# A change to a kernel

A Trainium2 kernel in Tile. Each change is traced through the code before it is run; then its result is given, and at the end why.

## The inputs

From the reference program:

~~~python
D_MODEL = 1024
BATCH = 1
SEQ = 512
DEPTH = 1
NSA_HEADS = 8
NSA_KV_GROUPS = 2
NSA_HEAD_DIM = 64
CMP_LEN = 32
CMP_STRIDE = 16
CMP_HIDDEN = 256
SEL_BLOCK = 64
SEL_TOPK = 16
WINDOW = 512
MLA_HEADS = 8
MLA_NOPE = 64
MLA_ROPE = 32
MLA_V = 64
MLA_Q_RANK = 384
MLA_KV_RANK = 256
ROPE_THETA = 10000.0
D_FF = 4 * D_MODEL
Q_BLOCK = 128
EPS = 1e-6
FORCE_BONUS = 1000.0
NSA_HG = NSA_HEADS // NSA_KV_GROUPS
NSA_Q_DIM = NSA_HEADS * NSA_HEAD_DIM
NSA_KV_DIM = NSA_KV_GROUPS * NSA_HEAD_DIM
IN_SPLITS = (NSA_Q_DIM, NSA_KV_DIM, NSA_KV_DIM, NSA_KV_DIM, NSA_KV_DIM, NSA_KV_DIM, NSA_KV_DIM,
             3 * NSA_HEADS, MLA_Q_RANK, MLA_KV_RANK, MLA_ROPE, D_MODEL, D_MODEL)
IN_DIM = sum(IN_SPLITS)
MIX_WIDTH = D_MODEL
M_HEADS = 4
M_HEAD_DIM = (MIX_WIDTH // 2) // M_HEADS
M_WIDTH = M_HEADS * M_HEAD_DIM
CONV_WIDTH = 4
CHUNK = 64
D_HEADS = 4
D_HEAD_DIM = (MIX_WIDTH // 2) // (2 * D_HEADS)
D_WIDTH = D_HEADS * 2 * D_HEAD_DIM
P_HEADS = 8
N_KEYS = 128
P_TOPK = 16
def setup_inputs(seed=0):
    out = dict(first_inputs(seed))
    for name, value in second_inputs(seed + 1).items():
        if name != "x":
            out[name + "_2"] = value
    return out
def setup_inputs(seed=0):
    import zlib
    import numpy as np
    out = dict(_drawn_inputs(seed))
    spreads = {}
    factors = {'b_ada': 3.286,
     'g_mix': 4.855,
     'pe_ck': 8.0,
     'w_ck1': 2.669,
     'pe_cv': 6.224,
     'g_cq': 8.0,
     'g_ckv': 8.0,
     'ada_b_2': 3.416,
     'norm1_g_2': 8.0,
     'conv_b_2': 25.184,
     'mlstm_norm_g_2': 8.0,
     'lambda_q1_2': 3.866,
     'lambda_k1_2': 3.61,
     'lambda_q2_2': 4.738,
     'lambda_k2_2': 4.072,
     'diff_norm_g_2': 8.0,
     'norm2_g_2': 8.0,
     'peer_w_query_2': 3.432,
     'peer_sub_keys_2': 3.425,
     'peer_u_2': 3.867,
     'peer_v_2': 3.453,
     'final_g_2': 8.416}
    for name, (base, spread) in spreads.items():
        noise = np.random.default_rng([zlib.crc32(name.encode()), seed]).standard_normal(out[name].shape)
        drawn = base * np.exp(spread * noise) if base else spread * noise
        out[name] = __import__('jax').numpy.asarray(drawn.astype(out[name].dtype))
    for name, factor in factors.items():
        out[name] = (out[name] * factor).astype(out[name].dtype)
    return out
~~~

## The kernel

This version passes the check below. Parts that the changes do not touch are left out, as marked.

~~~python
import math
from contextlib import ExitStack
import numpy as np
import concourse.bacc as bacc
import concourse.bass as bass
import concourse.tile as tile
from concourse import mybir
# ... lines 8 to 13 stand in the diff
OP = mybir.AluOpType
AX = mybir.AxisListType.X
PSUM = bass.MemoryType.PSUM
DRAM = bass.MemoryType.DRAM
S = 512
D = 1024
KD = D // 128
NT = S // 128
EPS = 1e-6
BIG = 1e30
def host_constants():
    f = np.float32
    c = {}
    p = np.arange(128)
    c["ident"] = np.eye(128, dtype=f)
    kk = np.arange(512) - 384
    dist = p[:, None] - kk[None, :]
    c["negd"] = np.where(dist >= 0, -dist, -BIG).astype(f)
    c["cmask"] = np.where(dist >= 0, 0.0, -BIG).astype(f)
    inv = (10000.0 ** (-np.arange(16) / 16.0)).astype(f)
    ang = np.arange(S, dtype=f)[:, None] * inv[None, :]
    cos, sin = np.cos(ang).T.astype(f), np.sin(ang).T.astype(f)
    cc = np.concatenate([cos, cos], 0)
    ss = np.concatenate([-sin, sin], 0)
    c["qtab"] = np.concatenate([np.ones((64, S), f), cc, ss], 0).astype(f)
    c["ktab"] = np.concatenate([cc, cc, ss, ss], 0).astype(f)
    sel = np.zeros((128, 128), f)
    sel[p, 64 + p % 64] = 1.0
    c["sel"] = sel
    c["bdk"] = np.concatenate([np.repeat((p[:, None] // 64 == np.arange(2)[None, :]), 32, 1),
                               np.zeros((128, 32))], 1).astype(f)
    c["bdv"] = np.repeat((p[:, None] // 32 == np.arange(4)[None, :]), 64, 1).astype(f)
    slopes = 2.0 ** -(np.arange(8) + 1.0)
    qs = np.zeros((128, 4))
# ... lines 48 to 50 left out
    c["qs"] = qs.astype(f)
    t = np.arange(S).reshape(NT, 128)
    ce = 16 * np.arange(32) + 31
    dc = t[:, :, None] - ce[None, None, :]
    nd = np.where((dc >= 0) & (np.arange(32) < 31), -dc, -BIG)
    c["cnd"] = np.broadcast_to(nd.transpose(1, 0, 2)[:, :, None, :], (128, NT, 8, 32)).reshape(128, -1).astype(f)
    sl = np.zeros((8, 32))
    for j in range(4):
        for g in range(2):
            sl[2 * j + g] = slopes[4 * g + j]
    sel4 = np.zeros((128, 4, 128), f)
    for i in range(4):
# ... lines 63 to 68 stand in the diff
def pack(c, names):
    off, parts, o = {}, [], 0
    for n in names:
        off[n] = (o, c[n].shape[1])
        parts.append(c[n])
        o += c[n].shape[1]
    return np.ascontiguousarray(np.concatenate(parts, 1)), off
# ... lines 76 to 82 stand in the diff
V2 = [("ada_b_2", 48), ("c_2", 8), ("norm1_g_2", 8), ("norm2_g_2", 8), ("conv_w_2", 32), ("conv_b_2", 8), ("mlstm_norm_g_2", 4),
      ("diff_norm_g_2", 1)]
class K:
    def __init__(self, tc, A, offs, tap):
        self.tc, self.nc, self.A, self.offs, self.tap = tc, tc.nc, A, offs, tap
        self.es = ExitStack()
        self.n = 0
    def pool(self, name, bufs=1, side=None, space=None, es=None):
        kw = {}
        if space is not None:
            kw["space"] = space
        if side is not None:
            kw["side"] = side
        if space is None or space == PSUM:
            kw["reuse_waits"] = "tile"
        return (es or self.es).enter_context(self.tc.tile_pool(name=name, bufs=bufs, **kw))
    def base(self):
# ... lines 100 to 102 left out
        self.w_es = ExitStack()
# ... lines 104 to 106 left out
        self.psum("ps1", mm=3, sc=2, tp=2, av=1)
        self.dram = self.pool("dram", 1, space=DRAM)
        self.ident = self.const.tile([128, 128], FT, name="ident")
# ... lines 110 to 118 left out
        self.ps = self.pool(name, 1, space=PSUM, es=self.psum_es)
        self.banks = banks
    def bank(self, tag="mm"):
        return self.ps.tile([128, 512], FT, name=tag, tag=tag, bufs=self.banks[tag])
    def taps(self, name, ap, shape=None):
        if name in self.tap:
            t = self.tap[name]
            self.nc.sync.dma_start(t, ap)
# ... lines 127 to 136 left out
        ps = self.bank("tp")
# ... lines 138 to 141 left out
    def split(self, view, shape=None, tag="w", pool=None, bufs=None, hi_eng="act", lo_eng="dve"):
        nc = self.nc
        pool = pool or self.wsp
        shape = shape or list(view.shape)
        kw = {} if bufs is None else {"bufs": bufs}
        hi = pool.tile(shape, FR, name=tag + "h", tag=tag + "h", **kw)
        lo = pool.tile(shape, FR, name=tag + "l", tag=tag + "l", **kw)
        self.split_to(hi, lo, view, hi_eng, lo_eng)
        return hi, lo
    def split_to(self, hi, lo, view, hi_eng="act", lo_eng="dve"):
        nc = self.nc
        if hi_eng == "act":
            nc.scalar.copy(hi, view)
        elif hi_eng == "dve":
            nc.vector.tensor_copy(hi, view)
        else:
            nc.gpsimd.tensor_copy(hi, view)
        eng = nc.vector if lo_eng == "dve" else nc.gpsimd
        eng.tensor_tensor(lo, view, hi, OP.subtract)
    def mm3(self, out, a, b, first, last):
        nc = self.nc
        nc.tensor.matmul(out, a[0], b[0], start=first, stop=False)
        nc.tensor.matmul(out, a[0], b[1], start=False, stop=False)
        nc.tensor.matmul(out, a[1], b[0], start=False, stop=last)
    def wload(self, w, c0, n, kc=KD, k0=0):
        t = self.wraw.tile([128, 8, 256], FT, name="wraw", tag="wraw")
        v = t.rearrange("p a b -> p (a b)")[:, :kc * n].rearrange("p (k n) -> p k n", k=kc)
# ... lines 169 to 181 stand in the diff
        kc = unit[0].shape[1]
        for k in range(kc):
            self.mm3(ps, (unit[0][:, k, :], unit[1][:, k, :]), (rhs[0][:, k, :], rhs[1][:, k, :]),
                     k == 0, k == kc - 1)
        return ps
    def ada(self, w, bias, ccol, part, mod, pool):
        nc = self.nc
        acc = pool.tile([128, 2048], FT, name="adacc", tag="adacc", bufs=1)
        for k in range(KD):
            t = self.wraw.tile([128, 8, 256], FT, name="wraw", tag="wraw").rearrange("p a b -> p (a b)")
# ... lines 192 to 194 left out
            else:
                nc.vector.scalar_tensor_tensor(acc, t, ccol[:, k:k + 1], acc, op0=OP.mult, op1=OP.add)
        ps = self.bank("tp")
# ... lines 198 to 200 left out
        nc.vector.tensor_tensor(mod[:, part * 16:(part + 1) * 16], ps[:, :16],
                                bias[:, part * 16:(part + 1) * 16], OP.add)
    def rinv(self, ps, n, pool, name):
        nc = self.nc
        r = pool.tile([128, 512], FT, name=name, tag="rinv")
        nc.scalar.activation(r, ps, AF.Sqrt, bias=self.eps, scale=1.0 / n)
# ... lines 207 to 213 left out
        nc.tensor.matmul(ps, self.ones, sq, start=first, stop=last)
# ... lines 215 to 225 left out
def softmax_head(kk, pool, lhsT, rhs, T, bias, scale, sums):
    nc = kk.nc
    n = (T + 1) * 128
    sc = kk.bank("sc")
# ... lines 230 to 256 left out
def block1(kk, stop=None):
    nc, A, tc = kk.nc, kk.A, kk.tc
    ph = ExitStack()
    v1 = kk.vecs(V1, "v1")
    kk.v2 = kk.vecs(V2, "v2")
# ... lines 262 to 270 left out
        xr = xp.tile([128, NT, D], FT, name="xr")
# ... lines 272 to 285 left out
    onT = tuple(ao.tile([128, 4, S], FR, name="on" + n) for n in "hl")
    C = consts(ao, "consts2")
# ... lines 288 to 293 left out
    with ExitStack() as es:
        cp = kk.pool("cmp", 1, es=es)
        raw = kk.wload(win, 512, 256)
# ... lines 297 to 351 left out
    kz, vr = {}, {}
    for nm, c0 in (("s", 768), ("w", 1024)):
        raw = kk.wload(win, c0, 256)
        u = kk.wunit(raw[:, :, 0:128])
        ps = kk.projT(u, h)
# ... lines 357 to 362 left out
        ps = kk.projT(u, h)
        vt = npool.tile([128, S], FT, name="vt", tag="sneg", bufs=3)
        nc.scalar.copy(vt, ps)
        ps = kk.bank("tp")
        for t in range(NT):
            nc.tensor.transpose(ps[:, t * 128:(t + 1) * 128], vt[:, t * 128:(t + 1) * 128], kk.ident)
        v = npool.tile([128, NT, 128], FT, name="vr" + nm)
        nc.vector.tensor_copy(v, ps.rearrange("p (t n) -> p t n", t=NT))
        vr[nm] = v
    qp = []
# ... lines 373 to 385 left out
    raw = kk.wload(win, 1280, 128)
    ps = kk.projT(kk.wunit(raw), h)
    gT = npool.tile([32, S], FT, name="gT")
    nc.scalar.activation(gT, ps[:32, :], AF.Sigmoid)
    ps = kk.bank("tp")
# ... lines 391 to 395 left out
    for T in range(NT):
        q0 = T * 128
        o = npool.tile([128, S], FT, name="o", tag="o", bufs=2)
        sc = kk.bank("sc")
# ... lines 400 to 460 left out
    with ExitStack() as es:
# ... lines 462 to 467 left out
        for i in range(5):
# ... lines 469 to 471 left out
            raw, o = units[i]
# ... lines 473 to 481 left out
        ps = kk.projT(kk.wunit(wkr), h)
        kt = cp.tile([128, S], FT, name="kt", tag="sq", bufs=2)
        nc.vector.tensor_tensor(kt, ps, C["ktab"], OP.mult)
        ps = kk.bank("mm")
        nc.tensor.matmul(ps, C["sel"], kt, start=True, stop=True)
        nc.scalar.copy(krot[64:128, :], ps[64:128, :])
        for a, (lo, hi, g, n) in enumerate(((0, 3, v1["g_cq"], 384), (3, 5, v1["g_ckv"], 256))):
# ... lines 489 to 492 left out
        raw = kk.wload(A["w_uv"], 0, 512, kc=2)
        u = kk.wsp.tile([128, 8, 128], FR, name="wh", tag="wh").rearrange("p a b -> p (a b)").rearrange(
            "p (k n) -> p k n", k=2)
        l = kk.wsp.tile([128, 8, 128], FR, name="wl", tag="wl").rearrange("p a b -> p (a b)").rearrange(
            "p (k n) -> p k n", k=2)
# ... lines 498 to 520 left out
        ps = kk.projT(kk.wunit(e), (cT[0][:, 0:3, :], cT[1][:, 0:3, :]))
        qm = ap_.tile([128, S], FT, name="qm", tag="qm", bufs=2)
        nc.vector.tensor_tensor(qm, ps, C["qtab"], OP.mult)
        u = kk.wsp.tile([128, 8, 128], FR, name="wh", tag="wh")[:, :2, :64]
        l = kk.wsp.tile([128, 8, 128], FR, name="wl", tag="wl")[:, :2, :64]
        kk.split_to(u, l, rk[:, :, (i % 4) * 64:(i % 4) * 64 + 64])
        ps = kk.bank("mm")
# ... lines 528 to 534 left out
        for T in range(NT):
# ... lines 536 to 548 left out
    for T in range(NT):
        out_T(kk, o[:, T, :], omT, T, ap_)
    gd = [kk.dram.tile([128, KD, S], FT, name=f"gd{i}") for i in range(2)]
# ... lines 552 to 583 left out
    kk.x_es = ExitStack()
    kk.xp = kk.pool("x1", 1, side="right", es=kk.x_es)
# ... lines 586 to 601 left out
    with ExitStack() as es:
        fp = kk.pool("mlp", 1, es=es)
        for q in range(4):
            r = tuple(fp.tile([128, KD, S], FR, name="r" + n, tag="r" + n, bufs=2) for n in "hl")
            for c in range(0, 1024, 256):
                raw = kk.wload(A["w_fc1"], q * 1024 + c, 256)
# ... lines 608 to 615 left out
            for c in range(0, D, 256):
                raw = kk.wload(A["w_fc2"], c, 256, k0=q * 8)
# ... lines 618 to 631 left out
def block2(kk):
    nc, A = kk.nc, kk.A
# ... lines 634 to 638 left out
    pb = kk.pool("b2", 1, es=ph)
    C = {}
    t = pb.tile(list(A["consts3"].shape), FT, name="consts3")
    nc.sync.dma_start(t, A["consts3"])
    C = {n: t[:, o:o + w] for n, (o, w) in kk.offs["consts3"].items()}
    with ExitStack() as es:
        np_ = kk.pool("n2", 1, es=es)
        sc = np_.tile([128, KD], FT, name="siluc")
# ... lines 647 to 662 left out
    ge = kk.pool("mgate", 1, es=ge_es)
# ... lines 664 to 671 left out
    wh = kk.wsp.tile([128, 8, 128], FR, name="wh", tag="wh")[:, :, :64]
    wl = kk.wsp.tile([128, 8, 128], FR, name="wl", tag="wl")[:, :, :64]
    kk.split_to(wh, wl, gw)
    ps = kk.bank("mm")
    for k in range(KD):
        kk.mm3(ps[:64, :], (wh[:, k, :], wl[:, k, :]), (h[0][:, k, :], h[1][:, k, :]), k == 0, k == KD - 1)
    g4 = lambda name: ge.tile([4, S], FT, name=name)
# ... lines 679 to 682 left out
    nc.scalar.activation(ax, ax, AF.Exp, scale=-1.0)
# ... lines 684 to 690 left out
    for T in range(NT):
        sl = slice(T * 128, T * 128 + 128)
        last = slice(T * 128 + 127, T * 128 + 128)
# ... lines 694 to 703 left out
    nc.scalar.activation(em, em, AF.Exp, scale=-1.0)
    ps = kk.bank("tp")
    pairs = [(j, T) for T in range(NT) for j in range(T + 1)]
    for i, (j, T) in enumerate(pairs):
        nc.tensor.transpose(ps[:, i * 4:i * 4 + 4], bt[:, T, j * 128:(j + 1) * 128], kk.ident[:4, :4])
    for T in range(NT):
# ... lines 710 to 715 left out
        ps = kk.projT(kk.wunit(c0), h)
# ... lines 717 to 727 left out
    for c in range(4):
        raw = kk.wload(win, c * 256, 256)
# ... lines 730 to 732 left out
    def rows(c0, dst):
        for c in range(2):
            raw = kk.wload(win, c0 + c * 256, 256)
# ... lines 736 to 745 left out
    for c in range(2):
        raw = kk.wload(win, 1536 + c * 256, 256)
# ... lines 748 to 753 left out
    for hd in range(4):
# ... lines 755 to 762 left out
        for j in range(NT):
            n = S - j * 128
            W = ma.tile([128, S], FT, name="W", tag="W", bufs=2)
            for T in range(j, NT):
                i = pairs.index((j, T))
                src = cd[:, T, :] if T == j else cc[:, T * 128:(T + 1) * 128]
                nc.scalar.activation(W[:, T * 128:(T + 1) * 128], src, AF.Exp, bias=gc[:, i * 4 + hd:i * 4 + hd + 1],
                                     scale=-1.0)
            sc = kk.bank("sc")
# ... lines 772 to 792 left out
    def head_norm(o, g, scale, mul, k0):
        ss = pb.tile([128, NT * 4], FT, name="hss", tag="hss", bufs=2)
        junk = pb.tile([128, 128], FT, name="junk", tag="junk", bufs=2)
        for T in range(NT):
            for i in range(4):
                nc.scalar.activation(junk, o[:, T, i, :], AF.Square, accum_out=ss[:, T * 4 + i:T * 4 + i + 1])
        nc.scalar.activation(ss, ss, AF.Sqrt, bias=kk.eps, scale=1.0 / 128)
# ... lines 800 to 815 left out
    with ExitStack() as es:
# ... lines 817 to 822 left out
        for i in range(2):
            nc.vector.scalar_tensor_tensor(lj, lv[:, 2 * i, :], 1.0, lv[:, 2 * i + 1, :], op0=OP.mult, op1=OP.mult,
                                           accum_out=lam[:, i:i + 1])
# ... lines 826 to 829 left out
        for w, c0 in (("q", 2056), ("k", 2568)):
            for c in range(2):
                raw = kk.wload(win, c0 + c * 256, 256)
# ... lines 833 to 848 left out
        for i in range(4):
            av = kk.bank("av")
            for T in range(NT):
# ... lines 852 to 858 left out
                nc.vector.scalar_tensor_tensor(Pm[0][:, :n], Pm[1][:, :n], sm[:, 1:2], Pm[0][:, :n],
                                               op0=OP.mult, op1=OP.add)
# ... lines 861 to 864 left out
            nc.scalar.copy(od[:, :, i, :], av.rearrange("p (t n) -> p t n", t=NT))
        kk.taps("od", od.rearrange("p a b c -> p (a b c)"))
        head_norm(od, v2["diff_norm_g_2"], 1.0 - (0.8 - 0.6), None, 4)
    with ExitStack() as es:
        np_ = kk.pool("n3", 1, es=es)
        ssq = kk.bank("sc")
        for c in range(0, D, 256):
            raw = kk.wload(A["w_out_2"], c, 256)
            for j in range(2):
                i = c // 128 + j
                ps = kk.projT(kk.wunit(raw[:, :, j * 128:(j + 1) * 128]), oT)
                nc.vector.scalar_tensor_tensor(x1[:, i, :], ps, mod[:, 16 + i:17 + i], x1[:, i, :],
                                               op0=OP.mult, op1=OP.add)
                kk.sumsq(ssq, x1[:, i, :], i, i == 0, i == KD - 1, np_)
        kk.taps("x4T", x1)
        kk.norm_mod(x1, v2["norm2_g_2"], mod[:, 24:32], mod[:, 32:40], ssq, h, np_)
    ph.close()
    for i in (0, 1):
# ... lines 883 to 889 stand in the diff
    mod = kk.mod2
    x1 = kk.x1
    kk.psum("ps3", mm=2, g=2, tr=2, act=2)
    u_view = A["peer_u_2"].rearrange("(i j) d -> j i d", j=128)
    v_view = A["peer_v_2"].rearrange("(i j) d -> j i d", j=128)
    gd = kk.dram.tile([128, NE, ND * 128], FT, name="gd_p")
    xrd = kk.dram.tile([128, NT, D], FT, name="xrd")
    gad = kk.dram.tile([128, NE, ND * 128], FT, name="gad")
    with ExitStack() as es:
        tp_ = kk.pool("xrow", 2, es=es)
        for t in range(NT):
            xs = tp_.tile([128, D], FT, name="xs", tag="xs")
            for q in range(2):
                ps = kk.bank("g")
                for k in range(4):
                    nc.tensor.transpose(ps[:, k * 128:(k + 1) * 128], x1[:, q * 4 + k, t * 128:(t + 1) * 128], kk.ident)
# ... lines 906 to 929 stand in the diff
        nc.scalar.dma_start(sk, A["peer_sub_keys_2"].rearrange("h p n k -> n (h p) k"))
        for c in range(8):
            raw = kk.wload(A["peer_w_query_2"], c * 256, 256)
            for j in range(2):
                i = 2 * c + j
# ... lines 935 to 1002 stand in the diff
        nc.scalar.activation(g, g, AF.Exp)
        sm = tk.tile([128, 8], FT, name="gsm", tag="gsm", bufs=1)
# ... lines 1005 to 1126 stand in the diff
    nc.scalar.dma_start(fg, A["final_g_2"][None, :].to_broadcast([128, D]))
    for q in range(2):
        ps = kk.bank("act")
        for k in range(4):
            nc.tensor.matmul(ps[:, k * 128:(k + 1) * 128], mod[:, 40 + q * 4 + k:41 + q * 4 + k].to_broadcast([128, 128]),
                             kk.ident, start=True, stop=True)
        nc.scalar.copy(g2[:, q * 512:(q + 1) * 512], ps)
    for t in range(NT):
        xr = fp.tile([128, D], FT, name="xr", tag="xr", bufs=2)
        nc.scalar.dma_start(xr, xrd[:, t, :])
        y = fp.tile([128, D], FT, name="fy", tag="fy", bufs=2)
        for q in range(2):
            sl = slice(q * 512, (q + 1) * 512)
            src = gacc[t][:, sl] if t < NG else accs[t - NG][q]
            nc.vector.tensor_tensor(y[:, sl], src, g2[:, sl], OP.mult)
        nc.vector.tensor_tensor(y, y, xr, OP.add)
        sq = fp.tile([128, D], FT, name="fsq", tag="fsq", bufs=1)
        ss = fp.tile([128, 1], FT, name="fss", tag="fss", bufs=2)
        nc.scalar.activation(sq, y, AF.Square, accum_out=ss)
        nc.scalar.activation(ss, ss, AF.Sqrt, bias=kk.eps, scale=1.0 / D)
        nc.vector.reciprocal(ss, ss)
# ... lines 1148 to 1154 stand in the diff
peer_sub_keys_2 peer_u_2 peer_v_2 final_g_2""".split()
FLAT = ("c", "c_2", "pe_ck", "pe_cv", "conv_w_2")
def kernel(**inputs):
    arrays, offs = {}, {}
    for n in INPUTS:
        a = np.asarray(inputs[n])
        if n in FLAT:
            a = a.reshape(-1)
        elif a.ndim > 1:
            a = a[0]
        arrays[n] = np.ascontiguousarray(a)
    hc = host_constants()
    for i, names in enumerate((C0, C1, C2, C3, C4)):
        arrays[f"consts{i}"], offs[f"consts{i}"] = pack(hc, names)
    nc = bacc.Bacc("TRN2", target_bir_lowering=False, num_devices=1)
    A = {n: nc.dram_tensor(f"in_{n}", a.shape, mybir.dt.from_np(a.dtype), kind="ExternalInput").ap()
         for n, a in arrays.items()}
    out = nc.dram_tensor("out", (S, D), FT, kind="ExternalOutput").ap()
    with tile.TileContext(nc) as tc:
        kk = K(tc, A, offs, {})
# ... lines 1175 to 1179 left out
    r = run_bass_kernel_spmd(nc, [{f"in_{n}": a for n, a in arrays.items()}], core_ids=[0])
    return np.asarray(r.results[0]["out"]).reshape(1, S, D)
~~~

## The check

Each version is built for the chip and then run in the instruction-level simulator with its race detector on. The run must end, and the outputs must be finite and agree with the reference within bounds. A version can fail by a data race, a semaphore race, a deadlock, NaN or inf, wrong values, a read of memory that it has not written, or a refusal by the build. The simulator fills memory that was never written with NaN and refuses most reads of bytes that still belong to an earlier tile. Tile gives a tile its slot at its first write; tiles of one tag take their slots in the order in which the code first writes them, while other ready work may be reordered; a deadlock over slots is found when the kernel is built.

## Change 1, to the kernel above

~~~diff
--- before.py
+++ after.py
@@ -8,6 +8,7 @@
 from concourse.bass_utils import run_bass_kernel_spmd
 FT = mybir.dt.float32
 FR = mybir.dt.float32r
+BF = mybir.dt.bfloat16
 I32 = mybir.dt.int32
 U32 = mybir.dt.uint32
 AF = mybir.ActivationFunctionType
@@ -63,6 +64,9 @@
         sel4[i, i] = 1.0
     c["sel4"] = sel4.reshape(128, 512)
     c["tdiag"] = np.where(p[:, None] <= p[None, :], 0.0, BIG).astype(f)
+    st = np.cumsum([0] + [16 // (i + 1) for i in range(15)])
+    c["st"] = np.broadcast_to(st.astype(f)[None, :], (128, 16))
+    c["dst"] = np.broadcast_to(np.diff(st, prepend=0).astype(f)[None, :], (128, 16))
     c["iota"] = np.broadcast_to(p.astype(f)[None, :], (128, 128))
     c["csl"] = np.broadcast_to(sl.reshape(1, 256), (128, 256)).astype(f)
     return c
@@ -76,7 +80,7 @@
 C0 = ["ident"]
 C1 = ["negd", "bdk", "bdv", "qs", "cnd", "csl"]
 C2 = ["cmask", "qtab", "ktab", "sel"]
-C4 = ["iota"]
+C4 = ["iota", "st", "dst"]
 C3 = ["cmask", "sel4", "tdiag"]
 V1 = [("b_ada", 48), ("c", 8), ("g_mix", 8), ("g_mlp", 8), ("g_final", 8), ("g_cq", 3), ("g_ckv", 2),
       ("pe_ck", 16), ("pe_cv", 16)]
@@ -169,13 +173,13 @@
         src = w[k0 * 128:(k0 + kc) * 128, c0:c0 + n].rearrange("(k p) n -> p k n", p=128)
         self.nc.sync.dma_start(v, src)
         return v
-    def wunit(self, view):
+    def wunit(self, view, lo_eng="dve"):
         kc = view.shape[1]
         hi = self.wsp.tile([128, 8, 128], FR, name="wh", tag="wh")[:, :kc, :]
         lo = self.wsp.tile([128, 8, 128], FR, name="wl", tag="wl")[:, :kc, :]
         def sh(t):
             return t if len(view.shape) == 3 else t.rearrange("p k (a b) -> p k a b", a=view.shape[2])
-        self.split_to(sh(hi), sh(lo), view)
+        self.split_to(sh(hi), sh(lo), view, lo_eng=lo_eng)
         return hi, lo
     def projT(self, unit, rhs, tag="mm"):
         ps = self.bank(tag)
@@ -883,7 +887,8 @@
         kk.taps("h2" + "hl"[i], h[i].bitcast(FT))
 NG = 1
 ND = NT - NG
-NPRE = 24
+BOUND = 16
+NPRE = 40
 NE = 128
 def peer(kk, out):
     nc, A, h = kk.nc, kk.A, kk.h
@@ -906,24 +911,23 @@
                 nc.vector.tensor_copy(xs[:, q * 512:(q + 1) * 512], ps)
             nc.scalar.dma_start(xrd[:, t, :], xs)
     kk.x_es.close()
-    pers = ExitStack()
-    pp = kk.pool("pers", 1, es=pers, side="right")
-    h2r = [pp.tile([128, D], FT, name=f"h2r{t}") for t in range(NG)]
+    pp = kk.pool("pers", 1, side="right")
     widx = [pp.tile([128, 128], I32, name=f"widx{t}") for t in range(NG)]
     wg = [pp.tile([128, 128], FT, name=f"wg{t}") for t in range(NG)]
-    for t in range(NG):
-        for q in range(2):
-            pa, pb = kk.bank("tr"), kk.bank("tr")
-            for a, p in ((0, pa), (1, pb)):
-                for k in range(4):
-                    nc.tensor.transpose(p[:, k * 128:(k + 1) * 128],
-                                        h[a].bitcast(FT)[:, q * 4 + k, t * 128:(t + 1) * 128], kk.ident)
-            sl = h2r[t][:, q * 512:(q + 1) * 512]
-            nc.scalar.copy(sl, pa)
-            nc.vector.tensor_tensor(sl, sl, pb, OP.add)
-    sp_es = ExitStack()
-    sp = kk.pool("scores", 1, es=sp_es, side="right")
-    s = sp.tile([128, NT, 16, 128], FT, name="s")
+    tk_es = ExitStack()
+    tk = kk.pool("topk", 1, es=tk_es, side="right")
+    c4 = tk.tile(list(A["consts4"].shape), FT, name="c4")
+    nc.sync.dma_start(c4, A["consts4"])
+    C = {n: c4[:, o:o + w] for n, (o, w) in kk.offs["consts4"].items()}
+    iota = C["iota"]
+    sv = [tk.tile([128, 16, 16], FT, name=f"sv{t}") for t in range(NT)]
+    si = [tk.tile([128, 16, 16], U32, name=f"si{t}") for t in range(NT)]
+    def top16(vals, idx, x, scratch):
+        nc.vector.max(vals[:, 0:8], x)
+        nc.vector.max_index(idx[:, 0:8], vals[:, 0:8], x)
+        nc.vector.match_replace(scratch, vals[:, 0:8], x, -3e38)
+        nc.vector.max(vals[:, 8:16], scratch)
+        nc.vector.max_index(idx[:, 8:16], vals[:, 8:16], scratch)
     with ExitStack() as es:
         qp = kk.pool("query", 1, es=es)
         sk = qp.tile([128, 16, 128], FT, name="sk")
@@ -935,68 +939,99 @@
                 ps = kk.bank("tr")
                 nc.tensor.transpose(ps[:, :128], sk[:, i, :], kk.ident)
                 skT = qp.tile([128, 128], FT, name="skT", tag="skT", bufs=2)
-                nc.vector.tensor_copy(skT, ps[:, :128])
-                ps = kk.projT(kk.wunit(raw[:, :, j * 128:(j + 1) * 128]), h)
+                nc.scalar.copy(skT, ps[:, :128])
+                ps = kk.projT(kk.wunit(raw[:, :, j * 128:(j + 1) * 128], lo_eng="pool"), h)
                 qT = qp.tile([128, S], FT, name="qT", tag="qT", bufs=2)
                 nc.scalar.copy(qT, ps)
                 ps = kk.bank("g")
                 for t in range(NT):
                     nc.tensor.matmul(ps[:, t * 128:(t + 1) * 128], qT[:, t * 128:(t + 1) * 128], skT,
                                      start=True, stop=True)
-                nc.vector.tensor_copy(s[:, :, i, :], ps.rearrange("p (t n) -> p t n", t=NT))
+                s = qp.tile([128, S], FT, name="s", tag="s", bufs=3)
+                nc.scalar.copy(s, ps)
+                for t in range(NT):
+                    sc = qp.tile([128, 128], FT, name="s2", tag="s2", bufs=2)
+                    top16(sv[t][:, i, :], si[t][:, i, :], s[:, t * 128:(t + 1) * 128], sc)
     kk.w_es.close()
     up = kk.pool("up", 1)
-    gel = {}
-    def u_tile(j, spill):
+    def u_load(j):
         raw = up.tile([128, D], FT, name="ur", tag="ur", bufs=3)
         nc.sync.dma_start(raw, u_view[j])
-        hi = up.tile([128, KD, 128], FR, name="uh", tag="uh", bufs=2)
-        lo = up.tile([128, KD, 128], FR, name="ul", tag="ul", bufs=2)
-        for q in range(2):
-            ps = kk.bank("tr")
-            for k in range(4):
-                nc.tensor.transpose(ps[:, k * 128:(k + 1) * 128], raw[:, (q * 4 + k) * 128:(q * 4 + k + 1) * 128],
-                                    kk.ident)
-            v = ps.rearrange("p (k n) -> p k n", k=4)
-            kk.split_to(hi[:, q * 4:q * 4 + 4, :], lo[:, q * 4:q * 4 + 4, :], v)
-        ps = kk.bank("act")[:, :ND * 128]
-        for k in range(KD):
-            kk.mm3(ps, (hi[:, k, :], lo[:, k, :]), (h[0][:, k, NG * 128:], h[1][:, k, NG * 128:]), k == 0, k == KD - 1)
+        return raw
+    def u_pair():
+        return (up.tile([128, KD, 128], FR, name="uh", tag="uh", bufs=2),
+                up.tile([128, KD, 128], FR, name="ul", tag="ul", bufs=2))
+    def u_trans(raw, u, q):
+        ps = kk.bank("tr")
+        for k in range(4):
+            nc.tensor.transpose(ps[:, k * 128:(k + 1) * 128], raw[:, (q * 4 + k) * 128:(q * 4 + k + 1) * 128],
+                                kk.ident)
+        kk.split_to(u[0][:, q * 4:q * 4 + 4, :], u[1][:, q * 4:q * 4 + 4, :], ps.rearrange("p (k n) -> p k n", k=4))
+    def u_mm(ps, u, q):
+        for k in range(q * 4, q * 4 + 4):
+            kk.mm3(ps, (u[0][:, k, :], u[1][:, k, :]), (h[0][:, k, NG * 128:], h[1][:, k, NG * 128:]),
+                   k == 0, k == KD - 1)
+    def u_gelu(ps):
         ga = up.tile([128, ND * 128], FT, name="ga", tag="ga", bufs=3)
         nc.scalar.activation(ga, ps, AF.Gelu)
-        if spill:
-            nc.scalar.dma_start(gad[:, j, :], ga)
         return ga
-    tk_es = ExitStack()
-    tk = kk.pool("topk", 1, es=tk_es)
-    iota = tk.tile([128, 128], FT, name="iota")
-    nc.sync.dma_start(iota, A["consts4"])
-    st_es = ExitStack()
-    stp = kk.pool("stage", 1, es=st_es)
-    def top16(vals, idx, x, scratch):
-        nc.vector.max(vals[:, 0:8], x)
-        nc.vector.max_index(idx[:, 0:8], vals[:, 0:8], x)
-        nc.vector.match_replace(scratch, vals[:, 0:8], x, -3e38)
-        nc.vector.max(vals[:, 8:16], scratch)
-        nc.vector.max_index(idx[:, 8:16], vals[:, 8:16], scratch)
+    pre = [i * NE // NPRE for i in range(NPRE)]
+    staged, last = [], [False]
+    def u_stream():
+        raw = {i: u_load(pre[i]) for i in range(2)}
+        us, act, his, los = {}, None, None, None
+        for i in range(-1, NPRE + 1):
+            for sub in range(4):
+                t = None
+                if sub % 2 == 1 and staged and (sub == 1 or last[0]):
+                    nc.sync.dma_start(*staged.pop(0))
+                if sub % 2 == 0 and i + 1 < NPRE:
+                    if sub == 0:
+                        us[i + 1] = u_pair()
+                        if i + 3 < NPRE + 1 and i + 2 >= 2:
+                            raw[i + 2] = u_load(pre[i + 2])
+                    q = sub // 2
+                    t = (kk.bank("tr"), us[i + 1][0][:, q * 4:q * 4 + 4, :], us[i + 1][1][:, q * 4:q * 4 + 4, :])
+                    for k in range(4):
+                        nc.tensor.transpose(t[0][:, k * 128:(k + 1) * 128],
+                                            raw[i + 1][:, (q * 4 + k) * 128:(q * 4 + k + 1) * 128], kk.ident)
+                if sub == 0 and act is not None:
+                    nc.scalar.dma_start(gad[:, pre[i - 1], :], u_gelu(act))
+                    act = None
+                if 0 <= i < NPRE:
+                    if sub == 0:
+                        act = kk.bank("act")[:, :ND * 128]
+                    for k in (2 * sub, 2 * sub + 1):
+                        kk.mm3(act, (us[i][0][:, k, :], us[i][1][:, k, :]),
+                               (h[0][:, k, NG * 128:], h[1][:, k, NG * 128:]), k == 0, k == KD - 1)
+                if los is not None:
+                    v = los[0].rearrange("p (k n) -> p k n", k=4)
+                    nc.vector.tensor_tensor(los[2], v, los[1], OP.subtract)
+                if his is not None:
+                    nc.scalar.copy(his[1], his[0].rearrange("p (k n) -> p k n", k=4))
+                los, his = his, t
+                yield
+    stp = kk.pool("stage", 1, es=tk_es, side="right")
     def route(T):
-        sv = tk.tile([128, 16, 16], FT, name="sv", tag="sv", bufs=1)
-        si = tk.tile([128, 16, 16], U32, name="si", tag="si", bufs=1)
-        for i in range(16):
-            sc = tk.tile([128, 128], FT, name="s2", tag="s2", bufs=2)
-            top16(sv[:, i, :], si[:, i, :], s[:, T, i, :], sc)
         sif = tk.tile([128, 16, 16], FT, name="sif", tag="sif", bufs=1)
-        nc.vector.tensor_copy(sif, si)
-        cand = tk.tile([128, 8, 16, 16], FT, name="cand", tag="cand", bufs=1)
-        sv2 = sv.rearrange("p (h a) k -> p a h k", a=2)
+        nc.vector.tensor_copy(sif, si[T])
+        cand = tk.tile([128, 8, 50], FT, name="cand", tag="cand", bufs=1)
+        sv2 = sv[T].rearrange("p (h a) k -> p a h k", a=2)
         si2 = sif.rearrange("p (h a) k -> p a h k", a=2)
-        nc.vector.tensor_tensor(cand, sv2[:, 0, :, :, None].to_broadcast([128, 8, 16, 16]),
-                                sv2[:, 1, :, None, :].to_broadcast([128, 8, 16, 16]), OP.add)
+        o = 0
+        for lo, hi, n in ((0, 1, 16), (1, 2, 8), (2, 3, 5), (3, 4, 4), (4, 5, 3), (5, 8, 2), (8, 16, 1)):
+            m = hi - lo
+            nc.vector.tensor_tensor(cand[:, :, o:o + m * n].rearrange("p h (a b) -> p h a b", a=m),
+                                    sv2[:, 0, :, lo:hi, None].to_broadcast([128, 8, m, n]),
+                                    sv2[:, 1, :, None, 0:n].to_broadcast([128, 8, m, n]), OP.add)
+            o += m * n
+            yield
         fv = tk.tile([128, 8, 16], FT, name="fv", tag="fv", bufs=1)
         fp = tk.tile([128, 8, 16], U32, name="fp", tag="fp", bufs=1)
         for i in range(8):
-            sc = tk.tile([128, 256], FT, name="c2", tag="c2", bufs=2)
-            top16(fv[:, i, :], fp[:, i, :], cand[:, i].rearrange("p a b -> p (a b)"), sc)
+            sc = tk.tile([128, 50], FT, name="c2", tag="c2", bufs=2)
+            top16(fv[:, i, :], fp[:, i, :], cand[:, i, :], sc)
+            yield
         res = tk.tile([128, 3, 128], FT, name="res", tag="res", bufs=1)
         g = res[:, 2, :].rearrange("p (h k) -> p h k", h=8)
         nc.vector.tensor_tensor(g, fv, fv[:, :, 0:1].to_broadcast([128, 8, 16]), OP.subtract)
@@ -1005,122 +1040,227 @@
         nc.vector.tensor_reduce(sm, g, AX, OP.add)
         nc.vector.reciprocal(sm, sm)
         nc.vector.tensor_tensor(g, g, sm[:, :, None].to_broadcast([128, 8, 16]), OP.mult)
-        for a in range(2):
-            pi = tk.tile([128, 8, 16], U32, name="pi", tag="pi", bufs=1)
-            if a == 0:
-                nc.vector.tensor_scalar(pi, fp, 4, None, op0=OP.logical_shift_right)
-            else:
-                nc.vector.tensor_scalar(pi, fp, 15, None, op0=OP.bitwise_and)
-            pf = tk.tile([128, 128], FT, name="pf", tag="pf", bufs=1)
-            nc.vector.tensor_copy(pf, pi.rearrange("p h k -> p (h k)"))
-            oh = tk.tile([128, 128, 16], FT, name="oh", tag="oh", bufs=1)
-            nc.vector.tensor_tensor(oh, iota[:, None, 0:16].to_broadcast([128, 128, 16]),
-                                    pf[:, :, None].to_broadcast([128, 128, 16]), OP.is_equal)
-            o4 = oh.rearrange("p (h k) c -> p h k c", h=8)
-            nc.vector.tensor_tensor(o4, o4, si2[:, a, :, None, :].to_broadcast([128, 8, 16, 16]), OP.mult)
-            nc.vector.tensor_reduce(res[:, a, :], oh, AX, OP.add)
-        return res
-    def scatter(T, res):
+        pf = tk.tile([128, 128], FT, name="pf", tag="pf", bufs=1)
+        nc.vector.tensor_copy(pf, fp.rearrange("p h k -> p (h k)"))
+        yield
+        ge = tk.tile([128, 128, 16], BF, name="ge", tag="ge", bufs=1)
+        tm = tk.tile([128, 128, 16], BF, name="tm", tag="tm", bufs=1)
+        pb = pf[:, :, None].to_broadcast([128, 128, 16])
+        nc.vector.tensor_tensor(ge, pb, C["st"][:, None, :].to_broadcast([128, 128, 16]), OP.is_ge)
+        yield
+        di = tk.tile([128, 8, 16], FT, name="di", tag="di", bufs=1)
+        nc.vector.tensor_copy(di[:, :, 0:1], si2[:, 0, :, 0:1])
+        yield
+        nc.vector.tensor_tensor(di[:, :, 1:], si2[:, 0, :, 1:], si2[:, 0, :, 0:15], OP.subtract)
+        yield
+        nc.gpsimd.tensor_tensor(tm, ge, C["dst"][:, None, :].to_broadcast([128, 128, 16]), OP.mult)
+        yield
+        yield from (None,) * 3
+        ss = tk.tile([128, 128], FT, name="ss", tag="ss", bufs=1)
+        nc.vector.tensor_reduce(ss, tm, AX, OP.add)
+        yield
+        nc.vector.tensor_tensor(pf, pf, ss, OP.subtract)
+        yield
+        g4 = ge.rearrange("p (h k) c -> p h k c", h=8)
+        nc.gpsimd.tensor_tensor(g4, g4, di[:, :, None, :].to_broadcast([128, 8, 16, 16]), OP.mult)
+        yield
+        yield from (None,) * 3
+        nc.vector.tensor_reduce(res[:, 0, :], ge, AX, OP.add)
+        yield
+        nc.vector.tensor_tensor(tm, iota[:, None, 0:16].to_broadcast([128, 128, 16]), pb, OP.is_equal)
+        yield
+        t4 = tm.rearrange("p (h k) c -> p h k c", h=8)
+        nc.gpsimd.tensor_tensor(t4, t4, si2[:, 1, :, None, :].to_broadcast([128, 8, 16, 16]), OP.mult)
+        yield
+        yield from (None,) * 3
+        nc.vector.tensor_reduce(res[:, 1, :], tm, AX, OP.add)
+        yield
+        routed[T] = res
+    def scatter(T):
+        res = routed[T]
         ps = kk.bank("g")
         for a in range(3):
             nc.tensor.transpose(ps[:, a * 128:(a + 1) * 128], res[:, a, :], kk.ident)
         rT = tk.tile([128, 3, 128], FT, name="rT", tag="rT", bufs=2)
         nc.scalar.copy(rT, ps[:, :384].rearrange("p (a n) -> p a n", a=3))
-        stg = stp.tile([128, 128, 128], FT, name="stg", tag="stg", bufs=1)
-        for t4 in range(32):
-            ps = kk.bank("g")
-            for q in range(4):
-                t = t4 * 4 + q
-                a = tk.tile([128, 128], FT, name="oa", tag="oa", bufs=3)
-                b = tk.tile([128, 128], FT, name="ob", tag="ob", bufs=3)
-                nc.vector.tensor_scalar(a, iota, rT[:, 0, t:t + 1], rT[:, 2, t:t + 1], op0=OP.is_equal, op1=OP.mult)
-                nc.gpsimd.tensor_scalar(b, iota, rT[:, 1, t:t + 1], None, op0=OP.is_equal)
-                nc.tensor.matmul(ps[:, q * 128:(q + 1) * 128], a, b, start=True, stop=True)
-            nc.scalar.copy(stg[:, :, t4 * 4:t4 * 4 + 4].rearrange("p j t -> p t j"),
-                           ps.rearrange("p (t j) -> p t j", t=4))
-        for q in range(4):
-            nc.scalar.dma_start(gd[:, q * 32:(q + 1) * 32, (T - NG) * 128:(T - NG + 1) * 128],
-                                stg[:, q * 32:(q + 1) * 32, :])
-    for T in range(NT):
-        res = route(T)
-        if T < NG:
+        stg = [stp.tile([128, 64, 128], FT, name="stg", tag="stg", bufs=3) for _ in range(2)]
+        ab, bank = {}, {}
+        for step in range(35):
+            g = step
+            if g < 32:
+                ab[g] = [tk.tile([128, 4, 128], FT, name="o" + "ij"[a], tag="o" + "ij"[a], bufs=3) for a in range(2)]
+                for a in range(2):
+                    nc.vector.tensor_tensor(ab[g][a], iota[:, None, :].to_broadcast([128, 4, 128]),
+                                            rT[:, a, g * 4:g * 4 + 4, None].to_broadcast([128, 4, 128]), OP.is_equal)
+            g = step - 1
+            if 0 <= g < 32:
+                for q in range(4):
+                    nc.scalar.activation(ab[g][0][:, q, :], ab[g][0][:, q, :], AF.Copy,
+                                         scale=rT[:, 2, g * 4 + q:g * 4 + q + 1])
+            g = step - 2
+            if 0 <= g < 32:
+                bank[g] = kk.bank("g")
+                for q in range(4):
+                    nc.tensor.matmul(bank[g][:, q * 128:(q + 1) * 128], ab[g][0][:, q, :], ab[g][1][:, q, :],
+                                     start=True, stop=True)
+            g = step - 3
+            if 0 <= g < 32:
+                pv = bank[g].rearrange("p (t j) -> p t j", t=4)
+                for q in range(2):
+                    nc.scalar.copy(stg[q][:, :, g * 4:g * 4 + 4].rearrange("p j t -> p t j"),
+                                   pv[:, :, q * 64:(q + 1) * 64])
+            yield
+        for q in range(8):
+            staged.append((gd[:, q * 16:(q + 1) * 16, (T - NG) * 128:(T - NG + 1) * 128],
+                           stg[q // 4][:, (q % 4) * 16:(q % 4) * 16 + 16, :]))
+    routed = {}
+    order = list(range(NG, NT)) + list(range(NG))
+    fill = u_stream()
+    def advance(gen, n=1):
+        for _ in range(n):
+            if next(gen, 0) == 0:
+                return False
+        return True
+    man = kk.tc.manual_schedule()
+    man.__enter__()
+    first = route(order[0])
+    while advance(first, 2):
+        advance(fill)
+    for a, T in enumerate(order):
+        nxt = route(order[a + 1]) if a + 1 < NT else iter(())
+        if T >= NG:
+            for n, _ in enumerate(scatter(T)):
+                advance(fill)
+                advance(nxt, 2)
+            last[0] = a == ND - 1
+            while advance(nxt, 3):
+                advance(fill)
+            advance(fill, BOUND)
+        else:
             e = tk.tile([128, 128], FT, name="ef", tag="ef", bufs=1)
-            nc.vector.scalar_tensor_tensor(e, res[:, 0, :], 128.0, res[:, 1, :], op0=OP.mult, op1=OP.add)
+            nc.vector.scalar_tensor_tensor(e, routed[T][:, 0, :], 128.0, routed[T][:, 1, :], op0=OP.mult, op1=OP.add)
             nc.vector.tensor_copy(widx[T], e)
-            nc.vector.tensor_copy(wg[T], res[:, 2, :])
+            nc.vector.tensor_copy(wg[T], routed[T][:, 2, :])
             kk.taps("widx", e)
-            kk.taps("wg", res[:, 2, :])
-        else:
-            scatter(T, res)
-    for j in range(NPRE):
-        u_tile(j, True)
-    st_es.close()
+            kk.taps("wg", routed[T][:, 2, :])
+    while advance(fill):
+        pass
+    for x in staged:
+        nc.sync.dma_start(*x)
     tk_es.close()
-    sp_es.close()
+    gp = kk.pool("gat", 1, side="right")
+    h2r = [gp.tile([128, D], FT, name=f"h2r{t}") for t in range(NG)]
+    gacc = [gp.tile([128, D], FT, name=f"gacc{t}") for t in range(NG)]
+    for t in range(NG):
+        for q in range(2):
+            pa, pb = kk.bank("tr"), kk.bank("tr")
+            for a, p in ((0, pa), (1, pb)):
+                for k in range(4):
+                    nc.tensor.transpose(p[:, k * 128:(k + 1) * 128],
+                                        h[a].bitcast(FT)[:, q * 4 + k, t * 128:(t + 1) * 128], kk.ident)
+            sl = h2r[t][:, q * 512:(q + 1) * 512]
+            nc.scalar.copy(sl, pa)
+            nc.vector.tensor_tensor(sl, sl, pb, OP.add)
     kk.psum("ps4", acc=2 * ND, tr=1, act=1)
     accs = [[kk.ps.tile([128, 512], FT, name=f"acc{t}{q}") for q in range(2)] for t in range(ND)]
     vp = kk.pool("vp", 1)
-    gr = []
-    if NG:
-        gp = kk.pool("gat", 1)
-    def v_tile(j, ga):
-        raw = vp.tile([128, D], FT, name="vr", tag="vr", bufs=3)
-        nc.sync.dma_start(raw, v_view[j])
-        vh = vp.tile([128, D], FR, name="vh", tag="vh", bufs=2)
-        vl = vp.tile([128, D], FR, name="vl", tag="vl", bufs=2)
-        kk.split_to(vh, vl, raw, lo_eng="pool")
-        gt = vp.tile([128, ND * 128], FT, name="gt", tag="gt", bufs=3)
-        nc.sync.dma_start(gt, gd[:, j, :])
-        nc.vector.tensor_tensor(gt, gt, ga, OP.mult)
-        wh = vp.tile([128, ND * 128], FR, name="wgh", tag="wgh", bufs=2)
-        wl = vp.tile([128, ND * 128], FR, name="wgl", tag="wgl", bufs=2)
-        kk.split_to(wh, wl, gt)
-        for t in range(ND):
+    gact = [gp.tile([128, 128], FT, name=f"gact{t}") for t in range(NG)]
+    junk = gp.tile([128, D], FT, name="gjunk")
+    AHEAD = 5
+    def g_load(t, tab, k):
+        r = gp.tile([128, D], FT, name="gr", tag="gr", bufs=AHEAD + 1)
+        nc.gpsimd.indirect_dma_start(out=r, out_offset=None, in_=A[tab],
+                                     in_offset=bass.IndirectOffsetOnAxis(ap=widx[t][:, k:k + 1], axis=0))
+        return r
+    def g_use(t, tab, k, r):
+        if tab == "peer_u_2":
+            nc.vector.scalar_tensor_tensor(junk, r, 1.0, h2r[t], op0=OP.mult, op1=OP.mult,
+                                           accum_out=gact[t][:, k:k + 1])
+            return
+        if k == 0:
+            nc.scalar.activation(gact[t], gact[t], AF.Gelu)
+            nc.vector.tensor_tensor(wg[t], wg[t], gact[t], OP.mult)
+            nc.vector.tensor_scalar(gacc[t], r, wg[t][:, 0:1], None, op0=OP.mult)
+        else:
+            nc.vector.scalar_tensor_tensor(gacc[t], r, wg[t][:, k:k + 1], gacc[t], op0=OP.mult, op1=OP.add)
+    gsteps = [(t, tab, k) for t in range(NG) for tab in ("peer_u_2", "peer_v_2") for k in range(128)]
+    grows = {}
+    def gather_upto(done, upto):
+        for i in range(done, upto):
+            for a in range(i, min(len(gsteps), i + AHEAD + 1)):
+                if a not in grows:
+                    grows[a] = g_load(*gsteps[a])
+            g_use(*gsteps[i], grows[i])
+        return max(done, upto)
+    uraw, us, gas, vraw, vs, gts, ws = {}, {}, {}, {}, {}, {}, {}
+    fresh = [j for j in range(NE) if j not in pre]
+    def load_u(it):
+        if it < NE and it not in pre:
+            uraw[it] = u_load(it)
+    def load_v(it):
+        if it < NE:
+            vraw[it] = vp.tile([128, D], FT, name="vr", tag="vr", bufs=3)
+            nc.sync.dma_start(vraw[it], v_view[it])
+            gts[it] = vp.tile([128, ND * 128], FT, name="gt", tag="gt", bufs=4)
+            nc.sync.dma_start(gts[it], gd[:, it, :])
+            if it in pre:
+                gas[it] = up.tile([128, ND * 128], FT, name="ga", tag="ga", bufs=3)
+                nc.sync.dma_start(gas[it], gad[:, it, :])
+    def v_split(it):
+        if it < NE:
+            vs[it] = (vp.tile([128, D], FR, name="vh", tag="vh", bufs=2), vp.tile([128, D], FR, name="vl", tag="vl", bufs=2))
+            kk.split_to(*vs[it], vraw[it], lo_eng="pool")
+    def weights(it):
+        g = gts[it]
+        nc.vector.tensor_tensor(g, g, gas[it], OP.mult)
+        ws[it] = (vp.tile([128, ND * 128], FR, name="wgh", tag="wgh", bufs=3),
+                  vp.tile([128, ND * 128], FR, name="wgl", tag="wgl", bufs=3))
+        kk.split_to(*ws[it], g, hi_eng="dve")
+    def v_mm(it, t):
+        if 0 <= it < NE:
             sl = slice(t * 128, (t + 1) * 128)
             for q in range(2):
-                kk.mm3(accs[t][q], (wh[:, sl], wl[:, sl]), (vh[:, q * 512:(q + 1) * 512], vl[:, q * 512:(q + 1) * 512]),
-                       j == 0, j == NE - 1)
-    def gathered(t):
-        act = gp.tile([128, 128], FT, name="gact", tag="gact", bufs=1)
-        junk = gp.tile([128, D], FT, name="gjunk", tag="gjunk", bufs=1)
-        steps = []
-        def one_u(k):
-            r = gp.tile([128, D], FT, name="gr", tag="gr", bufs=6)
-            nc.gpsimd.indirect_dma_start(out=r, out_offset=None, in_=A["peer_u_2"],
-                                         in_offset=bass.IndirectOffsetOnAxis(ap=widx[t][:, k:k + 1], axis=0))
-            nc.vector.scalar_tensor_tensor(junk, r, 1.0, h2r[t], op0=OP.mult, op1=OP.mult,
-                                           accum_out=act[:, k:k + 1])
-        def mid():
-            nc.scalar.activation(act, act, AF.Gelu)
-            nc.vector.tensor_tensor(wg[t], wg[t], act, OP.mult)
-        def one_v(k):
-            r = gp.tile([128, D], FT, name="gr", tag="gr", bufs=6)
-            nc.gpsimd.indirect_dma_start(out=r, out_offset=None, in_=A["peer_v_2"],
-                                         in_offset=bass.IndirectOffsetOnAxis(ap=widx[t][:, k:k + 1], axis=0))
-            if k == 0:
-                nc.vector.tensor_scalar(gacc[t], r, wg[t][:, 0:1], None, op0=OP.mult)
+                kk.mm3(accs[t][q], (ws[it][0][:, sl], ws[it][1][:, sl]),
+                       (vs[it][0][:, q * 512:(q + 1) * 512], vs[it][1][:, q * 512:(q + 1) * 512]),
+                       it == 0, it == NE - 1)
+    LAG = 2
+    done = 0
+    if True:
+        for it in range(3):
+            load_u(it)
+        load_v(0)
+        load_v(1)
+        nxt = [j for j in fresh]
+        def trans(it, q):
+            if it < NE and it not in pre:
+                if q == 0:
+                    us[it] = u_pair()
+                u_trans(uraw[it], us[it], q)
+        trans(0, 0)
+        trans(0, 1)
+        for it in range(NE + LAG):
+            load_u(it + 3)
+            load_v(it + 2)
+            v_mm(it - LAG, 0)
+            trans(it + 1, 0)
+            if 1 <= it <= NE:
+                weights(it - 1)
+            ps = None
+            if it < NE and it not in pre:
+                ps = kk.bank("act")[:, :ND * 128]
+                u_mm(ps, us[it], 0)
             else:
-                nc.vector.scalar_tensor_tensor(gacc[t], r, wg[t][:, k:k + 1], gacc[t], op0=OP.mult, op1=OP.add)
-        for k in range(128):
-            steps.append(lambda k=k: one_u(k))
-        steps.append(mid)
-        for k in range(128):
-            steps.append(lambda k=k: one_v(k))
-        return steps
-    gacc = [pp.tile([128, D], FT, name=f"gacc{t}") for t in range(NG)]
-    steps = [x for t in range(NG) for x in gathered(t)]
-    done = 0
-    for j in range(NE):
-        if j < NPRE:
-            ga = up.tile([128, ND * 128], FT, name="ga", tag="ga", bufs=3)
-            nc.sync.dma_start(ga, gad[:, j, :])
-        else:
-            ga = u_tile(j, False)
-        v_tile(j, ga)
-        upto = min(len(steps), (j + 1) * len(steps) // (NE - 6) + 1)
-        for x in steps[done:upto]:
-            x()
-        done = upto
+                v_mm(it - LAG, 1)
+            trans(it + 1, 1)
+            if ps is not None:
+                u_mm(ps, us[it], 1)
+                gas[it] = u_gelu(ps)
+            for t in range(1 if ps is not None else 2, ND):
+                v_mm(it - LAG, t)
+            if 1 <= it:
+                v_split(it - 1)
+            done = gather_upto(done, min(len(gsteps), (it + 1) * len(gsteps) // (NE - 6) + 1))
+    man.__exit__(None, None, None)
     fp = kk.pool("fin", 1)
     g2 = fp.tile([128, D], FT, name="g2")
     fg = fp.tile([128, D], FT, name="fg")
@@ -1148,7 +1288,6 @@
         nc.vector.scalar_tensor_tensor(y, y, ss, fg, op0=OP.mult, op1=OP.mult)
         nc.sync.dma_start(out[t * 128:(t + 1) * 128, :], y)
     kk.psum_es.close()
-    pers.close()
 INPUTS = """x c w_ada b_ada g_mix w_in pe_ck w_ck1 w_ck2 pe_cv w_cv1 w_cv2 g_cq w_uq g_ckv w_uk w_uv w_o_nsa w_o_mla
 w_out g_mlp w_fc1 w_fc2 g_final c_2 ada_w_2 ada_b_2 norm1_g_2 w_in_2 conv_w_2 conv_b_2 mlstm_gate_b_2
 mlstm_norm_g_2 lambda_q1_2 lambda_k1_2 lambda_q2_2 lambda_k2_2 diff_norm_g_2 w_out_2 norm2_g_2 peer_w_query_2
~~~

### Trace

1. The diff in order.
   - Adds `BF` and the constants `st` and `dst`, both packed into `consts4`.
   - `wunit` gains `lo_eng`; `NPRE` goes from 24 to 40; `BOUND = 16` is new.
   - `pers` holds only `widx` and `wg`. `topk` moves to the right side, and `sv`/`si` are filled during the query projection.
   - `u_tile` becomes `u_stream` plus helpers (tags ur, uh, ul, ga; banks tr, act).
   - `route` uses 50 candidates and bf16 one-hots; `scatter` is a pipeline (tags oi, oj, stg; bank g).
   - `manual_schedule()` surrounds routing and the expert loop.
   - The expert loop is skewed (vr, vh, vl, gt, wgh, wgl, acc banks), and gathers run ahead on gr.

2. Candidates. Do 50 of 256 sums suffice? A pair (i,j) is beaten or tied by the (i+1)(j+1) pairs that dominate it, so only products up to 16 matter. The row lengths are 16,8,5,4,3,2,2,2 and eight ones, which total 50. The slices end at o = 16,24,29,33,36,42,50. `st` is 0,16,24,29,33,36,38,40,42,...,49, which has sixteen entries and matches those starts.

3. Decode. For fp = 30, `ge` is one for rows 0..3, and `dst` sums to 0+16+8+5 = 29, so the column is 1. `di` telescopes to si2[0][3]. Is bf16 exact here? `dst` is at most 16, the differences lie within ±127, and indices are at most 127, all exact. The reduces write fp32 `ss` and `res`. `pb` is a view of `pf`, so the later is_equal reads the column after `pf` has been reduced. `di[:, :, 0:1]` is written before `di` is used.

4. Engine legality. The new GpSimd products read and write SBUF only. `lo_eng="pool"` in `wunit` reads `raw` from wraw in SBUF. `u_trans` and `los` subtract from PSUM on VectorE with one PSUM input. The Copy activation takes a [128,1] scale, which the Trainium skill's "ScalarE: Activation LUTs" describes as a pointer operand.

5. `u_stream`. At i=-1, sub 0 transposes raw[0] q0; its hi is written in sub 1 and its lo in sub 2. Then q1 is transposed in sub 2, hi in sub 3, lo in sub 0 of i=0. The products for k=4,5 come in sub 2 of i=0, after that lo. At i=1 us[2] is first written in sub 1, after the last read of us[0] in i=0. A tr bank is freed two subs later, in time for its next turn. At i=37 raw[39] is loaded. At i=40 the last gelu spills pre[39]. The act bank is consumed before the next is begun.

6. Generators. `route` yields 36 times, so the first one takes 18 fills. A scatter runs 35 steps and advances the next route by 70, so that route completes. Scatter(T) reads `res` before its first yield, ahead of the next route's writes. The `while advance(nxt, 3)` loop then adds no fill. The fill has 42·4 = 168 steps: 18+35+16 = 69, then 120, then 155, so it is not exhausted before the third scatter ends.

7. Does stg (three slots, two taken per T) starve? T=1 takes slots 0 and 1 and queues eight DMAs. `advance(fill, 16)` contains exactly four sub 1 positions, so four pops occur, precisely the four that read stg[0]. T=2 takes slot 2 and then slot 0. The other four pops fall inside the 35 fills of scatter(2), freeing slot 1. T=3 takes slot 1 and, after the next four pops, slot 2. This closes with no surplus.

8. Scatter stages. Step s writes ab[s], scales ab[s-1], multiplies ab[s-2], and copies bank[s-3]. Three oi/oj buffers suffice because ab[s-3] was consumed at step s-1. Two g banks suffice because bank[s-4] was copied at step s-1. The last trips 32, 33, 34 drain it. Output row i and column j keep the layout of `gd`.

9. Space while stage is open, in bytes. topk: 640 + 8192 + 1024 + 1600 + 1024 + 448 + 1536 + 32 + 512 + 8192 + 1024 + 3072 + 12288 + 512 = 40096. stage: 98304. up: 12288+16384+4608 = 33280. h: 32768. pers: 1024. The sum is 205472 against about 208 KiB (per the Trainium skill's "SBUF — State Buffer"). It fits if the omitted base tiles are small. The later phase (up 33, h 32, vp 43, gat 37, fin 28 KB) is smaller.

10. Main loop, uraw. At `it`, `load_u(it+3)` leaves it+1, it+2, it+3 live: three of three. gt holds it-1..it+2: four of four. For ga, it=4 loads gas[6] while gas[3] is held and gas[1], gas[2] are consumed; there is space. wgh/wgl hold it-2 and it-1 of three. vh/vl hold one while `v_split(it-1)` writes the second. gr has six slots and six loads outstanding.

11. vr, three slots. At it=1 `load_v(3)` is written while vraw[0], [1], [2] are held, and `v_split(0)` comes only at the end of it=1. Is that a cycle? The sync queue would wait for the ACT and Pool reads of vraw[0]. Before those reads come `v_mm(-1)`, which does nothing, trans(2) with uraw[2] loaded earlier, weights(0) with gts[0] and gas[0] loaded earlier, and u_mm(1) with its gelu. None reads what a DMA behind vr[3] loads. In a middle trip, it=60, vr[62] waits for split(59); that split's predecessors need uraw[61], gts[59] and vraw[59], all issued earlier. Engines progressing in their own orders therefore likely have no cycle. If the manual mode allocates in one global written order, this would be refused; the printed lines do not settle that.

12. PE and PSUM. ps4 uses 6+1+1 = 8 banks. With one tr bank, each half is split before the next transpose. With one act bank, gelu follows both u_mm halves before the next trip. `v_mm` covers t 0,1,2 once each whether or not the trip is fresh, start at it=0 and stop at 127; its ws and vs were written a trip earlier. The trips 128 and 129 drain, and `v_split(128)` is guarded.

13. Gathers. 256 steps are reached by it=121. The k=0 peer_v step applies gelu after all 128 columns of `gact` are written. `h2r` is filled from `h` before use, and `gacc` stays in an open pool through the final loop. DRAM tiles gd and gad are written and read under the same names, so Tile orders them.

14. Weighing. Arithmetic, decode and lifetimes hold. The riskiest new access is the vr load at it=1, which outruns its three slots in written order; it likely closes because `kk.split_to(*vs[it], vraw[it], lo_eng="pool")` reads nothing queued behind that load. The stg reuse is closed by `advance(fill, BOUND)`. The forecast is a pass, with a slot deadlock at build the main residual risk.

Verdict before the run: it passes the check (chance of passing: 70 in 100).

### Result

The version deadlocked.

~~~text
DeadlockException: Deadlock detected!
Tile xr_23594 (needed by I-23595, InstDMACopy from kernel.py::1276) is waiting for a slot of tag 'xr' (without tag= or offset=, a tile's tag is its name) of pool 'fin' (bufs=2); all of that tag's slots are held by xr_23568, xr_23581.
Tile vr_14330 (needed by I-14331, InstDMACopy from kernel.py::1203) is waiting for a slot of tag 'vr' (without tag= or offset=, a tile's tag is its name) of pool 'vp' (bufs=3); all of that tag's slots are held by vr_14263, vr_14269, vr_14273.
If the tiles on a line above must be live at the same time, raise bufs= for their tag or give some of them another tag.
  line 1312, in kernel: with tile.TileContext(nc) as tc:
~~~

## Trying a fix

Step 11 names this fault as its reserve: `vr_14330` is `vraw[3]`, and `vr_14263`, `vr_14269`, `vr_14273` are `vraw[0]` to `vraw[2]`, held until splits written later. The skewed loop under `manual_schedule()` needs four slots, as `gt` has. The `xr` line is likely its consequence, through the final sums.

~~~diff
--- before.py
+++ after.py
@@ -1200,5 +1200,5 @@
     def load_v(it):
         if it < NE:
-            vraw[it] = vp.tile([128, D], FT, name="vr", tag="vr", bufs=3)
+            vraw[it] = vp.tile([128, D], FT, name="vr", tag="vr", bufs=4)
             nc.sync.dma_start(vraw[it], v_view[it])
             gts[it] = vp.tile([128, ND * 128], FT, name="gt", tag="gt", bufs=4)
~~~

At each trip `vraw[it - 1]` to `vraw[it + 2]` fit four slots, and the next load comes after `v_split(it - 1)`, so no wait points forward. The cost is 4096 bytes in a phase near 178 KB, below 208 KiB. Counts for `ur`, `gt`, `ga`, `gr`, `vh` and `wgh` close in written order. A race or wrong values that the build error hid remain possible, but a pass is likely. Chance of passing: 85 in 100.

The patched version passed the check.

The run confirms that a fourth `vr` slot cures the fault for the check; the patched version was not run on a chip. The reading of the `xr` line as a consequence was not tested alone. Nothing of the change is given up except 4096 bytes per partition. By count, calling `v_split(it - 1)` before `load_v(it + 2)` would also close it with three slots; that was not run.

## Why change 1 failed

Before the change, `v_tile` loaded `raw` and split it in the same call, so each tile's readers were written before the next load.

On a chip. The build stops while the instructions are being ordered, so no program exists and nothing reaches a chip.

The trace in hindsight. Step 11 went wrong in its conclusion. It closed the question for engines "progressing in their own orders" by what the work before the split reads, and passed over the order within a tag: the gelu into gas[1] stands on ACT before the split, and its ga tile comes after gas[3], whose load is queued behind vr[3]. `man.__enter__()` stands before routing and `man.__exit__` only after the expert loop. The loop is hand-skewed, which also suggests that written order is kept on each engine. Its own count was right but not decisive: the order of the ga tiles was needed to close the cycle.

Step 14 repeated the closure and reduced the deadlock to a residual risk.

The counts of step 10 for `ur`, `gt` and `gr` stand, and the patched version passed with them unchanged.

To carry over. When a hand-pipelined loop runs under `manual_schedule()`, count the tiles of each tag live at every first write in written order, including one whose last reader comes later in the same trip, and compare that with `bufs`. Do not let the slot be freed by a reader that stands, by engine order or by the order within a tag, behind the write that needs it.
